# Order of PSUM evacuation and next-node seeding in the main loop of a three-level fast causal convolution

A Trainium2 kernel in Tile, reviewed for correctness before it was run.

## The reference

~~~python
import numpy as np
def setup_inputs():
    B, S, D, K = 8, 4096, 512, 8
    return {
        "x": np.random.randn(B, S, D).astype(np.float32),
        "kernel": np.random.randn(K, D, D).astype(np.float32),
    }
def reference(x, kernel):
    B, S, D = x.shape
    K = kernel.shape[0]
    out = np.zeros_like(x)
    for k in range(K):
        if k == 0:
            shifted = x
        else:
            shifted = np.concatenate([np.zeros((B, k, D), dtype=np.float32), x[:, :-k, :]], axis=1)
        out += np.matmul(shifted, kernel[k])
    return out.astype(np.float32)
import numpy as _np_drawn
_drawn = setup_inputs
def setup_inputs():
    _np_drawn.random.seed(254267279)
    return _drawn()
~~~

## The kernel before

This version deadlocked:

~~~text
DeadlockException: Deadlock detected!
Tile xin_488 (needed by I-489, InstDMACopy from kernel.py::66) is waiting for a slot of tag 'xin' (without tag= or offset=, a tile's tag is its name) of pool 'x' (bufs=2); all of that tag's slots are held by xin_166, xin_486.
Tile pp_396 (needed by I-397, InstActivation from kernel.py::172) is waiting for a slot of tag 'pp' (without tag= or offset=, a tile's tag is its name) of pool 'p' (bufs=3); all of that tag's slots are held by pp_351, pp_353, pp_394.
If the tiles on a line above must be live at the same time, raise bufs= for their tag or give some of them another tag.
  line 261, in kernel: with _tile.TileContext(nc) as tc:
~~~

~~~python
from contextlib import ExitStack
import concourse.bass as bass
import concourse.tile as tile
from concourse import bass_utils, mybir
from concourse._compat import with_exitstack
from concourse.masks import make_identity
LO, HI, MID = 0, 1, 2
@with_exitstack
def kernel_body(
    ctx: ExitStack,
    tc: tile.TileContext,
    x: bass.AP,
    kernel: bass.AP,
    out: bass.AP,
):
    nc = tc.nc
    B, S, D = x.shape
    K = kernel.shape[0]
    P = 128
    DC = D // P
    RUN = B * S // P
    G = S // RUN
    NIT = RUN // K
    assert K == 8 and D == 512 and S % RUN == 0 and RUN % K == 0
    bf = mybir.dt.bfloat16
    f32 = mybir.dt.float32
    ADD = mybir.AluOpType.add
    SUB = mybir.AluOpType.subtract
    MUL = mybir.AluOpType.mult
    PSUM = bass.MemoryType.PSUM
    xr = x.rearrange("b (g t) d -> (b g) t d", t=RUN)
    orr = out.rearrange("b (g t) d -> (b g) t d", t=RUN)
    kr = kernel.rearrange("k (c p) d -> p c k d", p=P)
    wpool = ctx.enter_context(tc.tile_pool(name="w", bufs=1))
    spool = ctx.enter_context(tc.tile_pool(name="s", bufs=1))
    xpool = ctx.enter_context(tc.tile_pool(name="x", bufs=2))
    ppool = ctx.enter_context(tc.tile_pool(name="p", bufs=3, space=PSUM))
    qpool = ctx.enter_context(tc.tile_pool(name="q", bufs=1, space=PSUM))
    ctx.enter_context(tc.manual_schedule())
    ident = spool.tile([P, P], bf, name="ident")
    make_identity(nc, ident)
    zero = spool.tile([P, D], bf, name="zero")
    nc.vector.memset(zero, 0.0)
    W = {}
    for a in (MID, LO, HI):
        for b_ in (MID, LO, HI):
            for c_ in (MID, LO, HI):
                W[a, b_, c_] = wpool.tile([P, DC, D], bf, name=f"w{a}{b_}{c_}")
    XT = spool.tile([P, K, D], bf, name="XT")
    D4 = spool.tile([P, K, D], bf, name="D4")
    D42 = spool.tile([P, K, D], bf, name="D42")
    D421 = spool.tile([P, K, D], bf, name="D421")
    D41 = spool.tile([P, 4, D], bf, name="D41")
    D2 = spool.tile([P, 5, D], bf, name="D2")
    D21 = spool.tile([P, 4, D], bf, name="D21")
    D1 = spool.tile([P, 2, D], bf, name="D1")
    def tt(o, a, b, op):
        nc.vector.tensor_tensor(out=o, in0=a, in1=b, op=op)
    for k in range(4):
        pw = ppool.tile([P, 2, D], f32, name="pp") if k else qpool.tile([P, 2, D], f32, name="qq")
        for h in range(2):
            nc.tensor.matmul(pw[:, h], lhsT=ident, rhs=zero, start=True, stop=True)
    def load_x(i, h):
        xin = xpool.tile([P, 4, D], bf, name="xin")
        if i >= 0:
            nc.gpsimd.dma_start(out=xin, in_=xr[:, K * i + 4 * h:K * i + 4 * h + 4, :])
        else:
            nc.vector.memset(xin, 0.0)
            for b in range(B):
                nc.gpsimd.dma_start(
                    out=xin[b * G + 1:(b + 1) * G],
                    in_=xr[b * G:(b + 1) * G - 1, RUN - 8 + 4 * h:RUN - 4 + 4 * h, :])
        return xin
    def transpose_x(xin, h):
        nc.sync.dma_start_transpose(
            out=XT[:, 4 * h:4 * h + 4, :].rearrange("p j (c m) -> p (j c) m", m=P),
            in_=xin.rearrange("p j d -> p (j d)"))
    def pairs(z):
        return z.rearrange("p (a b) d -> p a (b d)", b=2)
    def prep_m():
        tt(D1[:, 0:2], XT[:, 7::-7], XT[:, 0:2], SUB)
        tt(pairs(D2[:, 1:5]), pairs(XT)[:, 3::-3], pairs(XT)[:, 0:2], ADD)
    def prep_d27():
        tt(D2[:, 0], XT[:, 5], XT[:, 7], ADD)
    def prep_d21():
        tt(D21[:, 0:4], D2[:, 0:4], D2[:, 1:5], SUB)
    def prep_d4(h):
        a, b = (XT[:, 4:8], XT[:, 0:4]) if h == LO else (XT[:, 0:4], XT[:, 4:8])
        tt(D4[:, 4 * h:4 * h + 4], a, b, ADD)
    def prep_d41(h):
        if h == LO:
            tt(D41[:, 0:2], D4[:, 7::-7], D4[:, 0:2], SUB)
        else:
            tt(D41[:, 2:4], D4[:, 3:5], D4[:, 4:6], SUB)
    def prep_d42(h):
        if h == LO:
            tt(pairs(D42)[:, 0:2], pairs(D4)[:, 3::-3], pairs(D4)[:, 0:2], ADD)
        else:
            tt(D42[:, 4:8], D4[:, 2:6], D4[:, 4:8], ADD)
    def prep_d421(h):
        if h == LO:
            tt(D421[:, 0:4:2], D42[:, 7:0:-6], D42[:, 0:4:2], SUB)
            tt(D421[:, 1:4:2], D42[:, 0:4:2], D42[:, 1:4:2], SUB)
        else:
            tt(D421[:, 4:8], D42[:, 3:7], D42[:, 4:8], SUB)
    xi = [load_x(-1, 0), load_x(-1, 1)]
    for h in range(2):
        transpose_x(xi[h], h)
    tt(D4[:, 5:8], XT[:, 1:4], XT[:, 5:8], ADD)
    tt(D42[:, 7], D4[:, 5], D4[:, 7], ADD)
    prep_d27()
    xi = [load_x(0, 0), load_x(0, 1)]
    transpose_x(xi[0], 0)
    prep_m()
    prep_d4(LO)
    prep_d21()
    prep_d41(LO)
    prep_d42(LO)
    transpose_x(xi[1], 1)
    prep_d4(HI)
    xi = [load_x(1, 0), load_x(1, 1)]
    with tc.tile_pool(name="wt", bufs=1) as tp:
        for c in range(DC):
            halves = []
            for h in range(2):
                wt = tp.tile([P, 4, D], f32, name="wt", bufs=3)
                nc.sync.dma_start(out=wt, in_=kr[:, c, 4 * h:4 * h + 4, :])
                halves.append(wt)
            mid4 = tp.tile([P, 4, D], f32, name="mid4")
            tt(mid4, halves[0], halves[1], SUB)
            for a, A in ((MID, mid4), (LO, halves[1]), (HI, halves[0])):
                mid2 = tp.tile([P, 2, D], f32, name="mid2", bufs=2)
                tt(mid2, A[:, 0:2], A[:, 2:4], SUB)
                for b_, V in ((MID, mid2), (LO, A[:, 2:4]), (HI, A[:, 0:2])):
                    tt(W[a, b_, MID][:, c], V[:, 0], V[:, 1], ADD)
                    nc.scalar.copy(out=W[a, b_, LO][:, c], in_=V[:, 1])
                    nc.scalar.mul(out=W[a, b_, HI][:, c], in_=V[:, 0], mul=-1.0)
    mpool = ctx.enter_context(tc.tile_pool(name="m", bufs=3))
    cpool = ctx.enter_context(tc.tile_pool(name="c", bufs=2))
    ypool = ctx.enter_context(tc.tile_pool(name="y", bufs=4))
    def product(bank, comp, w, start):
        for c in range(DC):
            nc.tensor.matmul(bank, lhsT=comp[:, c * P:(c + 1) * P], rhs=w[:, c, :],
                             start=start and c == 0, stop=c == DC - 1,
                             skip_group_check=True)
    class Node:
        pass
    def streams(a):
        if a == MID:
            return (XT[:, 0], [D1[:, 0], D1[:, 1]], [D2[:, 1], D2[:, 3]],
                    [D21[:, j] for j in range(4)])
        o = 4 * a
        return (D4[:, o], [D41[:, 2 * a], D41[:, 2 * a + 1]], [D42[:, o], D42[:, o + 2]],
                [D421[:, o + j] for j in range(4)])
    def node_a1(i, a):
        n = Node()
        n.i, n.a, n.s = i, a, streams(a)
        n.q = qpool.tile([P, 2, D], f32, name="qq")
        product(n.q[:, 1], n.s[1][1], W[a, MID, HI], True)
        nc.scalar.mul(out=n.q[:, 0], in_=n.q[:, 1], mul=-1.0)
        n.p = {}
        return n
    def node_a0u(n):
        product(n.q[:, 0], n.s[1][0], W[n.a, MID, LO], False)
        product(n.q[:, 1], n.s[0], W[n.a, MID, MID], False)
    def node_seed(n):
        for b_ in range(2):
            n.p[b_] = ppool.tile([P, 2, D], f32, name="pp")
            if b_ == LO:
                nc.scalar.copy(out=n.p[b_][:, 1], in_=n.q[:, 1])
            else:
                nc.scalar.mul(out=n.p[b_][:, 1], in_=n.q[:, 1], mul=-1.0)
        n.dts = cpool.tile([P, D], f32, name="dts")
        nc.scalar.copy(out=n.dts, in_=n.q[:, 0])
    def node_v(n, b_):
        p = n.p[b_]
        product(p[:, 1], n.s[2][b_], W[n.a, b_, MID], False)
        tt(p[:, 0], p[:, 1], n.dts, ADD if b_ == LO else SUB)
    ms = {}
    def node_l(n, b_, j):
        product(n.p[b_][:, j], n.s[3][2 * b_ + j], W[n.a, b_, j], False)
    def node_e(n, b_):
        p = n.p[b_]
        if n.a == MID:
            ms[b_] = mpool.tile([P, 2, D], f32, name="ms")
            nc.scalar.copy(out=ms[b_], in_=p)
        else:
            y = ypool.tile([P, 2, D], f32, name="y")
            tt(y, p, ms[b_], ADD if n.a == LO else SUB)
            t0 = K * n.i + 4 * n.a + 2 * b_
            nc.sync.dma_start(out=orr[:, t0:t0 + 2, :], in_=y)
    order = [(i, a) for i in range(NIT) for a in (MID, LO, HI)]
    nodes = [node_a1(*order[0])]
    node_a0u(nodes[0])
    node_seed(nodes[0])
    node_v(nodes[0], 0)
    node_v(nodes[0], 1)
    nodes.append(node_a1(*order[1]))
    for k, (i, a) in enumerate(order):
        cur = nodes[k]
        nxt = nodes[k + 1] if k + 1 < len(order) else None
        last = i + 1 == NIT
        if a == MID and not last:
            transpose_x(xi[0], 0)
        node_l(cur, 0, LO)
        node_l(cur, 0, HI)
        if nxt:
            node_a0u(nxt)
        node_l(cur, 1, LO)
        if cur.a == MID and nxt:
            node_seed(nxt)
        node_e(cur, 0)
        if cur.a != MID and nxt:
            node_seed(nxt)
        if a == MID:
            prep_d41(HI)
            prep_d42(HI)
            prep_d27()
        elif a == LO:
            if not last:
                prep_m()
            prep_d421(HI)
        elif not last:
            prep_d41(LO)
            prep_d42(LO)
            prep_d21()
        if nxt:
            node_v(nxt, 0)
            node_v(nxt, 1)
        if a == MID:
            prep_d421(LO)
        elif not last:
            prep_d4(LO if a == LO else HI)
        node_l(cur, 1, HI)
        if k + 2 < len(order):
            nodes.append(node_a1(*order[k + 2]))
        node_e(cur, 1)
        if a == LO and not last:
            transpose_x(xi[1], 1)
            if i + 2 < NIT:
                xi = [load_x(i + 2, 0), load_x(i + 2, 1)]
_INS = ['x', 'kernel']
_OUTS = [((8, 4096, 512), 'float32')]
def kernel(**inputs):
    import numpy as _np
    import concourse.bacc as _bacc
    import concourse.tile as _tile
    from concourse import mybir as _mybir
    from concourse.bass_utils import run_bass_kernel_spmd as _run
    nc = _bacc.Bacc("TRN2", target_bir_lowering=False, num_devices=1)
    arrays, args = {}, []
    for name in _INS:
        a = _np.ascontiguousarray(inputs[name])
        if a.dtype.kind in "iu":
            a = a.astype(_np.int64)
        arrays[f"in_{name}_dram"] = a
        args.append(nc.dram_tensor(f"in_{name}_dram", a.shape, _mybir.dt.from_np(a.dtype), kind="ExternalInput").ap())
    for i, (shape, dtype) in enumerate(_OUTS):
        dt = _mybir.dt.from_np(_np.dtype(dtype))
        args.append(nc.dram_tensor(f"out_{i}_dram", shape, dt, kind="ExternalOutput").ap())
    with _tile.TileContext(nc) as tc:
        kernel_body(tc, *args)
    r = _run(nc, [arrays], core_ids=[0])
    got = tuple(r.results[0][f"out_{i}_dram"] for i in range(len(_OUTS)))
    return got[0]
~~~

## The change

The kernel computes an 8-tap causal convolution with 512×512 taps as a three-level Toeplitz decomposition, using 27 bf16 products per block of eight time steps instead of 64. It keeps partial sums in PSUM, seeds them from ScalarE, and software-pipelines three nodes (MID, LO, HI) per block over 32 blocks. The change makes every node evacuate its first accumulator with `node_e(cur, 0)` before the next node is seeded. The three `pp` slots then suffice for the MID node as they already did for LO and HI.

~~~diff
--- before.py
+++ after.py
@@ -206,12 +206,10 @@
         node_l(cur, 0, HI)
         if nxt:
             node_a0u(nxt)
         node_l(cur, 1, LO)
-        if cur.a == MID and nxt:
-            node_seed(nxt)
         node_e(cur, 0)
-        if cur.a != MID and nxt:
+        if nxt:
             node_seed(nxt)
         if a == MID:
             prep_d41(HI)
             prep_d42(HI)
~~~

## The check

The check is the build for the chip, then a run in the instruction-level simulator with its race detector on. The run must end, and the outputs must be finite and agree with the reference within bounds. The ways it can end:

A. it passes
B. a data race: two accesses to the same memory (SBUF, PSUM or DRAM) that nothing orders, a PSUM bank conflict among them
C. a semaphore race: a wait that different increments can meet, or an increment or clear that is not ordered with a wait and can change what the wait sees
D. deadlock or hang: instructions wait on each other for ever, whether the build finds the cycle, the simulator stops, or the run times out
E. NaN or inf turns up in an output or on the way
F. wrong values: finite, but they differ from the reference by more than the check allows
G. a read of memory that was never written or still holds another tile's data, or an access out of bounds
H. the build refuses the kernel: no space, an operand or instruction that the hardware rules do not allow, or a check of the builder such as low-precision accumulation
I. the chip stops the program with an error

## The review, before the run

**PSUM slots (`pp`, 3 × 2 banks; `qq`, 1 × 2 banks; 8 banks in all).** On entry to a trip, `cur.p[0]` and `cur.p[1]` hold two slots. The third was released by `node_e(prev, 1)`. `node_seed(nxt)` takes that one for `p[0]`, then needs `cur.p[0]`'s slot for `p[1]`. Its release, `node_e(cur, 0)`, now comes earlier in program order for all three node kinds. On ScalarE the MID trip is the `ms` copy, then two seeds, then the `dts` copy, so the reported cycle is gone. The `xin_488` line was a consequence, since it waited on a transpose queued behind the stall.

**Other slots.** Each wait is met by an earlier instruction.
- `qq`: freed by the `dts` copy before `node_a1` of `k + 2`.
- `ms` (3): the last readers are in HI of the previous block.
- `dts` (2), `y` (4), `wt` (3) and `mid2` (2) are safe.
- `xin` (2): both transposes precede the two new loads.

**Written bits.** The eight zero products with `start=True` are meant to set the bits in all eight banks. Later `start=True` products rewrite a whole 512-column bank. The Trainium skill's PSUM page says ScalarE and VectorE writes leave the bits alone, so seeding and then accumulating with `start=False` works if the three `pp` warm-ups land in distinct slots. That is a small residual risk.

**Algebra.** The level identities check: Y_lo = M + D4_lo·W_hi, Y_hi = D4_hi·W_lo − M. At the innermost level, `W[.., HI] = -V0` matches the differences u(j−1) − u(j). `q[:, 0]` holds m0 − m1 and `q[:, 1]` holds m1, so both signs in `node_v` are right.

**Rolling SBUF operands.** These are single buffers updated in place, so program order decides which block each slice holds.
- `XT[0:4]` is replaced at MID, after `node_a0u` read `XT[:, 0]` in the preceding trip. Safe.
- `D4`: LO is rewritten in the LO trip and HI in the HI trip, after `prep_d41(LO)` and `prep_d42(LO)` read the old `D4[6:8]`. Safe.
- `D2[0]` from `prep_d27` is rewritten after `prep_d21` consumed it. Safe.
- `D1`, `D41` and `D21` are safe by the same tracing.
- `D42[:, 7]` is not safe.

`prep_d421(LO)` computes `tt(D421[:, 0:4:2], D42[:, 7:0:-6], D42[:, 0:4:2], SUB)`. Its first element must be e(−1) − e(0), where e(−1) is the previous block's `D42[7]`. In the MID trip, however, `prep_d42(HI)` runs first and writes `D42[:, 4:8]`, including index 7, for the current block. `prep_d421(LO)` runs only after `node_v`. Both are VectorE instructions in program order, so the read gets e(7) instead of e(−1).

The setup confirms it. `tt(D42[:, 7], D4[:, 5], D4[:, 7], ADD)` prepares e(−1) for block 0, but no instruction reads it before the first MID trip overwrites it.

**Size of the error.** `D421[0]` feeds `node_l(cur, 0, LO)` of the LO node with `W[LO, LO, LO]`, which is tap 7. The first output of every block of eight is off by (e(7) − e(−1))·w7. With e(7) = x7+x5+x3+x1 and e(−1) = x−1+x−3+x−5+x−7, the variance is 8 per channel. Over 512 channels the standard deviation is √4096 = 64, the same as the output itself. One time row in eight is therefore wrong at full scale and draws on future samples. All values stay finite, and the dependency is ordered, so no race is reported.

**Numerics otherwise.** Repeated bf16 rounding with three-level amplification costs roughly 1% of the output spread, which is secondary here.

**Operands.** Each VectorE instruction has at most one PSUM tensor input, and PSUM writes are fp32. SBUF peaks near 204 KiB per partition while the weights are prepared. The f32-to-bf16 casting loads are on gpsimd, and the DMA transposes are all on sync.

**Least trust:** the order of `prep_d42(HI)` and `prep_d421(LO)` in the MID trip.

A 4%, B 2%, C 1%, D 4%, E 1%, F 84%, G 2%, H 2%, I 0%

Forecast: F

## The result

The version gave wrong values.

~~~text
output 0 (8, 4096, 512): relative error 3.543e-01 (under 2e-2 is asked for); farthest at (4, 1808, 430): 256.7026672363281 for -67.552978515625
~~~

## The repair

A later version passed the same check. Against the failing version:

~~~diff
--- before.py
+++ after.py
@@ -211,9 +211,8 @@
         if nxt:
             node_seed(nxt)
         if a == MID:
+            prep_d421(LO)
             prep_d41(HI)
-            prep_d42(HI)
-            prep_d27()
         elif a == LO:
             if not last:
                 prep_m()
@@ -226,7 +225,8 @@
             node_v(nxt, 0)
             node_v(nxt, 1)
         if a == MID:
-            prep_d421(LO)
+            prep_d42(HI)
+            prep_d27()
         elif not last:
             prep_d4(LO if a == LO else HI)
         node_l(cur, 1, HI)
~~~

## Which parts matter

Each of these was run through the same check:

- only the part of the repair at lines 214 to 216 (from `prep_d41(HI)`) of the failing version: read memory that it had not written, or went out of bounds ("RuntimeError: Attempt to read data for sbuf tensor D42_108 (id: 37) accessed memory that's uninitialized")
- only the part of the repair at lines 229 to 229 (from `prep_d421(LO)`) of the failing version: read memory that it had not written, or went out of bounds ("RuntimeError: Attempt to read data for sbuf tensor D421_109 (id: 38) accessed memory that's uninitialized")

## Why

The fault is an overwrite that comes before its last read, in the MID trip of every block. `D42[:, 7]` is a single slice that carries e(7) = x1 + x3 + x5 + x7 of one block into the next, where it serves as e(−1).

Its reader in that role is `tt(D421[:, 0:4:2], D42[:, 7:0:-6], D42[:, 0:4:2], SUB)` in `prep_d421(LO)`, whose first element must be e(−1) − e(0). Its next writer is `tt(D42[:, 4:8], D4[:, 2:6], D4[:, 4:8], ADD)` in `prep_d42(HI)`.

In the failing code the `if a == MID:` group before `node_v` calls `prep_d42(HI)`. The group after `node_v` calls `prep_d421(LO)`. Both use VectorE, and the write stands first in program order, so the read returns e(7) of the current block. The read-after-write dependency is then enforced faithfully on the wrong order, and no race is reported.

`D421[:, 0]` alone is wrong. It feeds `node_l(cur, 0, LO)` of the LO node with `W[LO, LO, LO]`, which is tap 7, and lands in output row `K * n.i`. The error is (e(7) − e(−1))·w7. Away from the start of a sequence that is eight unit-variance samples over 512 channels, so its variance is 4096. The output's own variance is 8·512 = 4096.

One row in eight with an error as large as the output gives √(1/8) ≈ 0.3536 as a relative norm, against the reported 3.543e-01. The farthest point is at time 1808 = 8·226, the first row of a block. Its difference, 256.70 + 67.55 ≈ 324, is about five standard deviations of 64.

The reordering of `node_seed` and `node_e` did not introduce this. The prep calls stand in the same order in the earlier version, which deadlocked in the build and so never produced values.

In the repair, the line that matters is `prep_d421(LO)` at the head of the first MID group, ahead of `prep_d42(HI)`. `D42[:, 7]` still holds e(−1) there, and `D42[:, 0:4]` was written by `prep_d42(LO)` in the HI trip before, or in the setup for block 0. The earlier readers of `D421[:, 0:4]`, the previous block's LO products, are already behind it. This cures the fault: the data read is the right data, and the whole repair passed the check.

The partial runs do not isolate the ordering, because each half drops a call that the other half supplies.

- The first hunk alone leaves no `prep_d42(HI)` in the program. `D42[:, 4:7]` is then never written, yet `prep_d421(HI)` and the HI node's products read it. That gives the message on `D42_108`.
- The second hunk alone leaves no `prep_d421(LO)`. `D421[:, 0:4]` is then never written, and the LO node's `node_l` products read it. That gives the message on `D421_109`.

By the code, moving `prep_d421(LO)` before `prep_d42(HI)` should be enough, with `prep_d42(HI)` and `prep_d27()` left before `node_v` (not run). `prep_d27()` touches only `D2[:, 0]` and `XT`, so its move has nothing to do with the fault. The evidence does not settle whether delaying these two calls serves any other purpose, nor the exact error that remains after the repair.

## On a chip

A chip would be expected to give the same wrong rows, since the instructions are correctly synchronised but stand in the wrong order, and every later use follows from that order. This rests on the code and the arithmetic; no chip run is shown.

## The review in hindsight

The review named both the letter and the cause. The deciding step was to follow each in-place slice from block to block and find that "`prep_d42(HI)` runs first and writes `D42[:, 4:8]`, including index 7". It then noticed that the setup value of `D42[:, 7]` had no reader before its first overwrite.

The size estimate also held. "One time row in eight is therefore wrong at full scale" implies a relative error near 0.354, and the reported point lies on such a row. It looked past the edited lines to code that the deadlock had kept from running. The run shows no real flaw in it.

## What to carry to other kernels

When a change removes a deadlock, the code behind it may run for the first time, so review the whole loop and not just the edited lines. For a buffer updated in place across iterations, list which iteration's value each read needs and check that the read stands before the overwrite in program order; synchronisation preserves a wrong order as faithfully as a right one. A setup value that nothing reads before it is overwritten is a strong sign of such a swap. When an error shows up, compare its ratio and its index modulo the block size with the suspect term.
